# A change to a kernel

A Trainium2 kernel in Tile. Each change is traced through the code before it is run; then its result is given, and at the end why.

## The inputs

From the reference program:

~~~python
D_MODEL = 1024
BATCH = 1
SEQ = 1024
DEPTH = 1
H_R = 8
N_R = 64
C_R = H_R * N_R
DECAY_LORA = 64
AAA_LORA = 64
GATE_LORA = 128
RW_SIZES = (C_R, C_R, C_R, DECAY_LORA, AAA_LORA, GATE_LORA)
RW_COLS = sum(RW_SIZES)
LNX_EPS = 64e-5
H_M = 4
DK_M = 64
DV_M = 128
C_MQK = H_M * DK_M
C_MV = H_M * DV_M
ML_SIZES = (C_MQK, C_MQK, C_MV, C_MV, H_M, H_M)
ML_COLS = sum(ML_SIZES)
QK_CONV = 4
CHUNK = 64
GATE_CAP = 15.0
N_IN = RW_COLS + ML_COLS
D_MIX = C_R + C_MV
D_FF = 2816
FFN_CONV = 3
NORM_EPS = 1e-6
_first_inputs = first_inputs
_narrow_inputs = first_inputs
D_RNN = 1024
RNN_BLOCKS = 8
RNN_BLOCK_W = D_RNN // RNN_BLOCKS
CONV_W = 4
LRU_C = 8.0
N_HEADS = 8
QK_NOPE = 128
QK_ROPE = 64
QK_DIM = QK_NOPE + QK_ROPE
V_DIM = 128
Q_LORA = 256
KV_LORA = 256
ROPE_THETA = 10000.0
Q_BLOCK = 128
N_GROUPS = 8
EXPERTS_PER_GROUP = 8
N_EXPERTS = N_GROUPS * EXPERTS_PER_GROUP
TOP_K = 2
D_EXPERT = 256
MOE_BLOCK = 128
EPS = 1e-6
_drawn_inputs = setup_inputs
def setup_inputs(seed=0):
    out = dict(first_inputs(seed))
    for name, value in second_inputs(seed + 1).items():
        if name != "x":
            out[name + "_2"] = value
    return out
def setup_inputs(seed=0):
    import zlib
    import numpy as np
    out = dict(_drawn_inputs(seed))
    spreads = {}
    factors = {'conv_b_2': 7.234,
     'lru_ba_2': 64.0,
     'lru_bx_2': 64.0,
     'q_norm_g_2': 8.0,
     'kv_norm_g_2': 8.0,
     'qk_norm_q_g_2': 8.0,
     'qk_norm_k_g_2': 8.0,
     'router_bg_2': 64.0,
     'router_be_2': 64.0,
     'lru_wa_2': 4.461,
     'norm2_g_2': 4.715}
    for name, (base, spread) in spreads.items():
        noise = np.random.default_rng([zlib.crc32(name.encode()), seed]).standard_normal(out[name].shape)
        drawn = base * np.exp(spread * noise) if base else spread * noise
        out[name] = __import__('jax').numpy.asarray(drawn.astype(out[name].dtype))
    for name, factor in factors.items():
        out[name] = (out[name] * factor).astype(out[name].dtype)
    return out
~~~

## The kernel

This version passes the check below. Parts that the changes do not touch are left out, as marked.

~~~python
import numpy as np
from contextlib import ExitStack, contextmanager
import concourse.bass as bass
import concourse.tile as tile
import concourse.bacc as bacc
from concourse import mybir
F32 = mybir.dt.float32
F32R = mybir.dt.float32r
I32 = mybir.dt.int32
BF16 = mybir.dt.bfloat16
AF = mybir.ActivationFunctionType
OP = mybir.AluOpType
# ... lines 13 to 19 left out
EPS = 1e-6
# ... lines 21 to 29 left out
def _cols(*parts):
    out, at = [], 0
    for name, a in parts:
# ... lines 33 to 36 left out
        out.append(c)
# ... lines 38 to 44 left out
def _const(group, **arrays):
    out, at = [], 0
    for name, a in arrays.items():
# ... lines 48 to 51 left out
        out.append(a)
# ... lines 53 to 78 left out
        before=(np.arange(128)[None, :] > p),
# ... lines 80 to 89 left out
def layout(inp):
# ... lines 91 to 99 left out
    params.append(("router_b", np.concatenate([rb, np.zeros(56, rb.dtype)])))
    gq, gk = f["qk_norm_q_g_2"][0], f["qk_norm_k_g_2"][0]
    for n, g in (("q", gq), ("k", gk)):
        params.append(("gn" + n, g[:128]))
        params.append(("gr" + n, np.concatenate([g[128:160], g[160:192], g[160:192], g[128:160]])))
# ... lines 105 to 151 left out
class Bg:
    def __init__(self, gen):
        self.gen, self.live = gen, True
    def step(self):
        if not self.live:
            return None
        try:
            return next(self.gen)
# ... lines 160 to 166 left out
class Stream:
    def __init__(self, kern, pool, act, tag="w", kt=4, lag=2, bufs=3):
        self.k, self.pool, self.act, self.tag, self.kt, self.lag, self.bufs = kern, pool, act, tag, kt, lag, bufs
        self.jobs, self.tiles = [], []
# ... lines 171 to 175 left out
    def add(self, src, halves, evac, act=None):
        kc, m = src.shape[1], src.shape[2]
        first = len(self.tiles)
        for k in range(0, kc, self.kt):
            self.tiles.append((src[:, k:min(kc, k + self.kt)], min(kc, k + self.kt) - k, m))
        self.jobs.append((first, len(self.tiles) - first, m, halves, evac, act or self.act))
# ... lines 182 to 190 left out
    def split(self):
# ... lines 192 to 195 left out
        _, n, m = self.tiles[i]
# ... lines 197 to 202 left out
    def run(self):
        nc = self.k.nc
        j = 0
        while j < len(self.jobs):
            first, nt, m, halves, evac, (ah, al) = self.jobs[j]
            for hi, hf in enumerate(halves):
                ps = self.k.pg.tile([128, 512], F32, name="g", tag="g")
                n, total = 0, 3 * sum(self.tiles[first + t][1] for t in range(nt))
                for t in range(nt):
# ... lines 212 to 226 left out
                    if hi == len(halves) - 1:
                        del self.hl[first + t]
                        self.late.append([1, lambda: self.nsplit < len(self.tiles) and self.split()])
                self.late.append([self.lag, lambda e=evac, h=hf, p=ps, d=j + (hi == len(halves) - 1): (
# ... lines 231 to 235 left out
    def later(self, steps, fn):
        self.late.append([steps, fn])
    def step(self):
        try:
            return next(self.gen)
        except StopIteration:
            return None
    def until(self, job):
        while self.done < job and self.step() is not None:
            pass
class Kern:
    def __init__(self, nc, tc, I, ctx):
        self.nc, self.tc, self.I = nc, tc, I
# ... lines 249 to 253 left out
        for name, bufs in pools:
# ... lines 255 to 269 left out
        group, at, n = CST[name]
        return self.cst[group][:, at:at + n]
    def P(self, name, c=None):
        at, n = PCOLS[name]
        return self.pcol[:, at:at + n] if c is None else self.pcol[:, at + c:at + c + 1]
    def rsqrt(self, pool, y, t, tag="rs"):
        nc = self.nc
        u = pool.tile(list(t.shape), F32, name=tag + "u", tag=tag + "u")
        nc.vector.tensor_scalar(y.bitcast(I32), t.bitcast(I32), -0.5, 1597463007.0, op0=OP.mult, op1=OP.add)
        for _ in range(3):
            nc.vector.tensor_tensor(u, y, y, op=OP.mult)
            nc.vector.scalar_tensor_tensor(u, u, -0.5, t, op0=OP.mult, op1=OP.mult)
            nc.vector.scalar_tensor_tensor(y, u, 1.5, y, op0=OP.add, op1=OP.mult)
# ... lines 283 to 286 left out
    def norm_T(self, src, gname, HT, LT, pool, halves=(0, 1), pre=None, rows=None):
        nc = self.nc
        for half in halves:
            ss = pool.tile([128, 4], F32, name="ss")
            r = pool.tile([128, 4], F32, name="rr")
            xs = []
            for i in range(4):
# ... lines 294 to 296 left out
                nc.scalar.activation(junk, src[half * 4 + i], AF.Square, accum_out=ss[:, i:i + 1])
            nc.vector.tensor_scalar(ss, ss, 1.0 / D, EPS, op0=OP.mult, op1=OP.add)
            self.rsqrt(pool, r, ss)
            for i in range(4):
                x = pool.tile([128, D], F32, name="xs", bufs=4)
                nc.vector.tensor_scalar(x, src[half * 4 + i], r[:, i:i + 1], None, op0=OP.mult)
                xs.append(x)
                if rows is not None:
                    rows(half * 4 + i, x)
            for c in range(KC):
                ps = self.pm.tile([128, 4, 128], F32, name="tp", tag="m")
# ... lines 308 to 315 left out
    def weave(self, fg, bg, budget):
        wait = {id(g): 0 for g in fg}
        live = list(fg)
        owed = 0.0
        rounds = 0
        while live:
            rounds += 1
            for g in list(live):
                if wait[id(g)] > 0:
                    wait[id(g)] -= 1
                    continue
                try:
                    wait[id(g)] = (next(g) or 1) - 1
                except StopIteration:
                    live.remove(g)
            owed = min(owed, 0.0) + budget
            while bg is not None and owed > 0:
                t = bg.step()
                if t is None:
                    break
                owed -= t
        return rounds
    @staticmethod
    def drain(g):
        while True:
            try:
                next(g)
# ... lines 343 to 354 left out
    def headsum(self, src):
        nc = self.nc
        ps = self.pm.tile([128, 4, 2], F32, name="hs", tag="m")
# ... lines 358 to 360 left out
    def headbc(self, col):
# ... lines 362 to 365 left out
        ps = self.pm.tile([128, 4, 128], F32, name="hb", tag="m")
# ... lines 367 to 369 left out
    def rwkv_setup(self, ctx):
# ... lines 371 to 384 left out
        rp = self.rp = ctx.enter_context(tc.tile_pool(name="rwk", bufs=1))
# ... lines 386 to 399 left out
    def rwkv_s1(self, p, hf, rkv, U):
        nc, pm, rp = self.nc, self.pm, self.rp
        r, k, v = rkv
# ... lines 403 to 410 left out
        zps = pm.tile([128, 512], F32, name="z", tag="m")
# ... lines 412 to 417 left out
        aps = pm.tile([128, 512], F32, name="a", tag="m")
# ... lines 419 to 424 left out
        ss = rp.tile([128, 4, 2], F32, name="kss", bufs=1)
        nc.vector.tensor_scalar(ss, hs, 1e-24, None, op0=OP.max)
# ... lines 427 to 434 left out
        nc.gpsimd.tensor_tensor(rn, ss, self.mhalf.rearrange("p (a b) -> p a b", a=4), op=OP.pow)
# ... lines 436 to 475 left out
        ps = pm.tile([128, 8, 64], F32, name="vt", tag="m")
# ... lines 477 to 483 left out
        for g in range(2):
            cs = slice(4 * g, 4 * g + 4)
            ps = pm.tile([128, 4, 128], F32, name="bt", tag="m")
# ... lines 487 to 495 left out
        for g in range(2):
            cs = slice(4 * g, 4 * g + 4)
            gp = [pm.tile([128, 4, 128], F32, name=f"G{h}", tag="m") for h in range(2)]
# ... lines 499 to 528 left out
    def rwkv_inverse(self, A, AB, U):
        nc, pm, rp = self.nc, self.pm, self.rp
# ... lines 531 to 551 left out
        for g in range(8 // n):
# ... lines 553 to 558 left out
            def mm(lhs, rhs, nm):
                ps = pm.tile([128, n, 128], F32, name=nm, tag="m")
# ... lines 561 to 578 left out
    def rwkv_s2(self, p, hf, U, S):
        nc, pm, pc_, rp = self.nc, self.pm, self.pc, self.rp
# ... lines 581 to 615 left out
        y = W("y", tag="po")
# ... lines 617 to 621 left out
        sq = W("sq2", tag="po")
# ... lines 623 to 627 left out
        ss = rp.tile([128, 4, 2], F32, name="yss", bufs=1)
        rn = rp.tile([128, 4, 2], F32, name="yrn", bufs=1)
        nc.vector.tensor_scalar(ss, hs, 1.0 / 64, LNX_EPS, op0=OP.mult, op1=OP.add)
        nc.gpsimd.tensor_tensor(rn, ss, self.mhalf.rearrange("p (a b) -> p a b", a=4), op=OP.pow)
# ... lines 632 to 637 left out
        out = W("yo", tag="po")
# ... lines 639 to 656 left out
    def mlstm(self, mp, pmT, start, chunk):
        nc, pm, pc = self.nc, self.pm, self.pc
# ... lines 659 to 664 left out
        ps = pm.tile([128, 8, 64], F32, name="gt", tag="m")
# ... lines 666 to 669 left out
        for dst, at, j in ((ig, 0, 0), (z, 32, 4)):
# ... lines 671 to 681 left out
        for nm, src in (("lf", lf), ("ig", ig)):
            rows[nm] = rpool.tile([4, 1024], F32, name=nm + "r")
            for hf in range(2):
                ps = pm.tile([4, 4, 128], F32, name="gr", tag="m")
# ... lines 686 to 724 left out
        for nm, src in (("ib", ib), ("ws", wsa), ("em", m)):
            ps = pm.tile([128, 8, 4], F32, name="gc", tag="m")
# ... lines 727 to 736 left out
        big = bctx.enter_context(self.tc.tile_pool(name="mbig", bufs=1))
        qk = []
        for i in range(2):
# ... lines 740 to 742 left out
            qk.append(raw)
        qT, qS, kT = [], [], []
        cw = big.tile([128, 20], F32, name="cw")
        at = PCOLS["qk_conv_w"][0]
# ... lines 747 to 751 left out
        for i in range(4):
            f = 0.0625 if i < 2 else 0.5
            raw = qk[i]
            if i + 2 < 4:
# ... lines 756 to 758 left out
                qk.append(nx)
# ... lines 760 to 771 left out
            if i < 2:
                y = big.tile([128, 1024], F32, name=f"qs{i}")
                nc.gpsimd.tensor_tensor(y, x, SCb[:, i], op=OP.mult)
                qT.append(x)
                qS.append(y)
            else:
                kT.append(x)
# ... lines 779 to 789 left out
        nxt = fetch(0)
# ... lines 791 to 793 left out
        for c in range(8):
            tk = slice(c * 128, (c + 1) * 128)
            R1b, vraw, so = nxt
            if c < 7:
                nxt = fetch(c + 1)
            ps = pm.tile([128, 4, 128], F32, name="vt", tag="m")
# ... lines 800 to 823 left out
            if c < 7:
                ps = pm.tile([128, 2, 128], F32, name="kt", tag="m")
# ... lines 826 to 830 left out
            nd = [pc.tile([128, 2, 129], F32, name="nd", tag="ch", bufs=2) for _ in range(2)]
# ... lines 832 to 837 left out
            if c < 7:
                cp = pm.tile([128, 2, 129], F32, name="cs", tag="m")
# ... lines 840 to 849 left out
            ss = big.tile([128, 4], F32, name="mss", bufs=2)
# ... lines 851 to 858 left out
            for h in range(4):
                nc.scalar.activation(junk, nd[h % 2][:, h // 2, 0:128], AF.Square, scale=rec[:, h:h + 1],
                                     accum_out=ss[:, h:h + 1])
            nc.vector.tensor_scalar(ss, ss, 1.0 / 128, EPS, op0=OP.mult, op1=OP.add)
            self.rsqrt(big, rs, ss, "mrs")
# ... lines 864 to 872 left out
            ps = pm.tile([128, 4, 128], F32, name="ht", tag="m")
# ... lines 874 to 897 left out
    def load_T(self, pool, src, tag, bufs, rbufs=2):
# ... lines 899 to 904 left out
    def block1(self):
        nc, tc, I = self.nc, self.tc, self.I
# ... lines 907 to 909 left out
        with ExitStack() as c1:
# ... lines 911 to 913 left out
            with tc.tile_pool(name="nm", bufs=2) as nm:
                xt = []
                def pre(i):
                    x = nm.tile([128, 1024], F32, name="x", bufs=4)
                    nc.sync.dma_start(x, I["x"][i * 128:(i + 1) * 128])
                    xt.append(x)
# ... lines 920 to 926 left out
        with tc.tile_pool(name="wo", bufs=1) as wo, tc.tile_pool(name="mp", bufs=1) as mp:
            todo = []
            bg = Bg(self.w_out(wo, x1, todo))
            self.weave([self.mlstm(mp, pmT, bg.until, lambda *a: todo.append(a))], bg, 0.8)
            bg.until(True)
        self.ffn(x1)
        with tc.tile_pool(name="fin", bufs=2) as fp:
# ... lines 934 to 936 left out
            ss = fp.tile([128, 8], F32, name="ss", bufs=1)
            r = fp.tile([128, 8], F32, name="rr", bufs=1)
            for i in range(8):
                junk = fp.tile([128, 1024], F32, name="junk", bufs=1)
                nc.scalar.activation(junk, x1[i], AF.Square, accum_out=ss[:, i:i + 1])
            nc.vector.tensor_scalar(ss, ss, 1.0 / D, EPS, op0=OP.mult, op1=OP.add)
            self.rsqrt(fp, r, ss)
            for i in range(8):
                nc.vector.scalar_tensor_tensor(x1[i], x1[i], r[:, i:i + 1], g, op0=OP.mult, op1=OP.mult)
    def rwkv_all(self, ctx, st, wk, pmT):
        nc, I = self.nc, self.I
# ... lines 948 to 957 left out
        rkv = {}
        def rw_jobs(u):
            p, hf = units[u]
            for i, nm in enumerate("krv"):
                def ev(hf, ps, nm=nm):
                    t = rkv[u, nm] = rp.tile([128, 512], F32, name=nm + "T", bufs=2)
# ... lines 964 to 985 left out
        for t in range(9):
            fg = []
            if t > 0:
                fg.append(self.rwkv_s2(*units[t - 1], U.pop(t - 1), S[units[t - 1][0]]))
            if t < 8:
                U[t] = {}
                fg.append(self.rwkv_s1(*units[t], [rkv.pop((t, n)) for n in "rkv"], U[t]))
            self.weave(fg, st, 0.7)
# ... lines 994 to 996 left out
    def w_out(self, wo, x1, todo):
        nc, I = self.nc, self.I
        pend = []
        def add(tt, hf, p):
# ... lines 1001 to 1003 left out
            pend.append(lambda: nc.vector.tensor_tensor(xs, xs, p, op=OP.add))
# ... lines 1005 to 1013 left out
        for k in range(4):
# ... lines 1015 to 1018 left out
            ps.append((yh, yl) + W(k))
# ... lines 1020 to 1035 left out
    def ffn(self, x1):
        nc, tc, I = self.nc, self.tc, self.I
        with ExitStack() as c1:
            HT, LT = self.act_tiles()
            wk = c1.enter_context(tc.tile_pool(name="wk2", bufs=2))
            with tc.tile_pool(name="nm2", bufs=2) as nm:
# ... lines 1042 to 1072 left out
            for j in range(NJ):
                st.add(I["w_ffn_up"][j], (0, 1), ev_a(j))
                jobs.append(st.add(I["w_ffn_up"][NJ + j], (0, 1), ev_b(j)))
            for g in range(NJ // G):
                js = range(g * G, g * G + G)
                wd = []
                for j in js:
                    wd.append(self.load_T(fk, I["w_ffn_down"][j], "wd", G))
# ... lines 1081 to 1094 left out
    def colsum(self, ps, sq, parts, start, stop, at=0):
# ... lines 1096 to 1098 left out
    def block2(self):
        nc, tc, I = self.nc, self.tc, self.I
# ... lines 1101 to 1106 left out
        with ExitStack() as cp:
            self.psum(cp, ("pg", 3), ("pm", 5))
# ... lines 1109 to 1111 left out
            with tc.tile_pool(name="nm3", bufs=2) as nm:
# ... lines 1113 to 1118 left out
    def branches(self, act):
        nc, tc, I = self.nc, self.tc, self.I
        with ExitStack() as c1:
# ... lines 1122 to 1176 left out
            def gate(n, g, q, xh, xl, out):
                wh, wl = hs["w", n]
                ps = self.pm.tile([128, 512], F32, name="gps", tag="m")
# ... lines 1180 to 1184 left out
                a, s = W("la", 1, "xl"), th[0]
                nc.scalar.activation(a, th[0], AF.Exp, scale=col(0, n), bias=col(0, n))
                nc.scalar.activation(s, th[0], AF.Tanh, scale=col(1, n), bias=col(1, n))
                nc.scalar.activation(s, s, AF.Sqrt, scale=0.25)
                nc.vector.scalar_tensor_tensor(x, th[1], 1.0, x, op0=OP.add, op1=OP.mult)
                nc.vector.scalar_tensor_tensor(s, a, 1.0, s, op0=OP.add, op1=OP.mult)
                nc.vector.tensor_tensor(x, x, s, op=OP.mult)
                h = W("lh")
                nc.vector.tensor_tensor_scan(h, a, x, 0.0, op0=OP.mult, op1=OP.add)
                hs[n] = h
            def ev_y(n):
                def ev(hf, ps):
                    if hf == 0:
                        hs["y", n] = W("yy"), W("ty", 1, "xh")
                    cs = slice(hf * 512, hf * 512 + 512)
                    y, t = (z[:, cs] for z in hs["y", n])
                    nc.scalar.activation(y, ps, AF.Copy)
                    nc.scalar.activation(t, ps, AF.Square)
                    nc.gpsimd.tensor_scalar(t, t, 0.044715, 1.0, op0=OP.mult, op1=OP.add)
                    nc.gpsimd.tensor_tensor(t, t, y, op=OP.mult)
                    if hf == 1:
                        st.later(6, lambda: gelu(n))
                return ev
            def gelu(n):
                y, t = hs["y", n]
                nc.scalar.activation(t, t, AF.Tanh, scale=GELU_C)
                nc.vector.scalar_tensor_tensor(y, t, 1.0, y, op0=OP.add, op1=OP.mult)
                nc.vector.scalar_tensor_tensor(y, y, 0.5, hs.pop(n), op0=OP.mult, op1=OP.mult)
                self.split(y, GH[:, n], GL[:, n])
            for i in range(5):
                st.add(I["w_in_2"][i], (0, 1), ev_c(i))
            for n in range(8):
                st.add(I["w_in_2"][5 + n], (0, 1), ev_x(n))
                st.add(I["w_in_2"][13 + n], (0, 1), ev_y(n))
            def ev_b(n):
                def ev(hf, ps):
                    o = lp.tile([128, 512], F32, name="co", bufs=4)
                    nc.scalar.activation(o, ps, AF.Tanh, scale=0.5)
                    nc.gpsimd.tensor_scalar(o, o, 0.5, 0.5, op0=OP.mult, op1=OP.add)
                    nc.sync.dma_start(self.sbd[n][:, hf * 512:hf * 512 + 512], o)
                return ev
            def ev_a(n):
                def ev(hf, ps):
                    o = hs["ga", n, hf] = lp.tile([128, 512], F32, name="ga", tag="co", bufs=4)
                    nc.scalar.activation(o, ps, AF.Tanh, scale=0.5)
                    nc.gpsimd.tensor_scalar(o, o, 0.5, 0.5, op0=OP.mult, op1=OP.add)
                return ev
            def ev_o(n):
                def ev(hf, ps):
                    o = hs.pop(("ga", n, hf))
                    nc.vector.tensor_tensor(o, o, ps, op=OP.mult)
                    nc.sync.dma_start(self.mad[n][:, hf * 512:hf * 512 + 512], o)
                return ev
            for n in range(8):
                st.add(I["w_in_2"][29 + n], (0, 1), ev_b(n))
            for n in range(8):
                st.add(I["w_in_2"][21 + n], (0, 1), ev_a(n))
                st.add(I["w_rnn_o"][n], (0, 1), ev_o(n), (GH, GL))
            st.until(10 ** 6)
    def attention(self):
        nc, tc, I = self.nc, self.tc, self.I
        with ExitStack() as c1:
            self.psum(c1, ("ps", 2), ("pm", 2), ("pg", 1), ("po", 1))
            ap = self.ap = c1.enter_context(tc.tile_pool(name="att", bufs=1))
            R = lambda nm, n=8: ap.tile([128, n], F32, name=nm)
            big = lambda nm: ap.tile([128, 2, 1024], F32R, name=nm)
            self.cq = [big("cqH"), big("cqL")]
            self.ckv = [big("ckvH"), big("ckvL")]
            self.rq, self.rkv, self.kpss = R("rq"), R("rkv"), R("kpss")
            self.krd = ap.tile([128, 8, 128], F32, name="krd")
            self.tabq = ap.tile([128, 1024], F32, name="tabq")
            self.mask = ap.tile([128, 256], BF16, name="maskb")
            self.idb = ap.tile([128, 128], BF16, name="identb")
            nc.vector.tensor_copy(self.mask, self.C("mcaus"))
            nc.vector.tensor_copy(self.idb, self.ident)
            self.att_w = {}
            self.att_load(0)
            with tc.tile_pool(name="asetup", bufs=1) as sp:
                self.att_setup(sp)
            self.hp = c1.enter_context(tc.tile_pool(name="heads", bufs=2))
# ... lines 1265 to 1274 stand in the diff
        out.append((yield from g))
    def att_load(self, h):
        t = []
        for nm in ("w_uq", "w_ukv"):
            w = self.ap.tile([128, 2, 256], F32, name=nm, bufs=2)
            self.nc.sync.dma_start(w, self.I[nm][h])
            t.append(w)
        self.att_w[h] = t
    def att_setup(self, sp):
        nc, I = self.nc, self.I
        W = lambda nm, bufs=1, tag=None: sp.tile([128, 1024], F32, name=nm, tag=tag or nm, bufs=bufs)
        c = []
        for i in range(5):
            t = W("c", 5)
            nc.sync.dma_start(t, self.cqd[i])
            c.append(t)
        pos = sp.tile([128, 1024], I32, name="pos")
        src = I["positions_2"]
        nc.sync.dma_start(pos, bass.AP(tensor=src.tensor, offset=src.offset, ap=[[0, 128], [1, 1024]]))
        ang, n = W("ang"), W("turns")
        nc.vector.tensor_copy(ang, pos)
        nc.vector.tensor_scalar(ang, ang, self.C("freq"), None, op0=OP.mult)
        nc.vector.tensor_scalar(n, ang, 1 / (2 * np.pi), None, op0=OP.mult)
        nc.vector.tensor_scalar(n, n, MAGIC, None, op0=OP.add)
        nc.vector.tensor_scalar(n, n, MAGIC, None, op0=OP.subtract)
        for k in TWO_PI:
            nc.vector.scalar_tensor_tensor(ang, n, -k, ang, op0=OP.mult, op1=OP.add)
        base = W("rope", tag="turns")
        lo, hi = slice(0, 64), slice(64, 128)
        nc.scalar.activation(base[lo], ang[lo], AF.Sin, scale=0.5)
        nc.scalar.activation(base[hi], ang[hi], AF.Sin)
        nc.scalar.activation(base[lo], base[lo], AF.Square)
        nc.vector.tensor_scalar(base[lo], base[lo], -2.0, 1.0, op0=OP.mult, op1=OP.add)
        nc.vector.tensor_scalar(base[hi], base[hi], self.C("sign")[hi], None, op0=OP.mult)
        nc.vector.tensor_scalar(self.tabq, base, self.P("grq", 0), None, op0=OP.mult)
        tabk = W("tabk", tag="ang")
        nc.vector.tensor_scalar(tabk, base, self.P("grk", 0), None, op0=OP.mult)
        ss = sp.tile([128, 3, 8], F32, name="css")
        for j, (src, g, dst) in enumerate((((c[0], c[1]), "q_norm_g_2", self.cq), ((c[2], c[3]), "kv_norm_g_2", self.ckv),
                                           ((c[4],), None, None))):
            sq = []
            for t in src:
                q = W("sq", 2)
                nc.scalar.activation(q, t, AF.Square)
                sq.append(q)
            ps = self.pm.tile([128, 8], F32, name="cs", tag="m")
            for i in range(8):
                for k, q in enumerate(sq):
                    kp = 64 if g is None else 128
                    nc.tensor.matmul(ps[:, i:i + 1], lhsT=q[:kp, i * 128:i * 128 + 128], rhs=self.C("one")[:kp],
                                     start=k == 0, stop=k == len(sq) - 1)
            if g is None:
                nc.vector.tensor_copy(self.kpss, ps)
                continue
            nc.vector.tensor_scalar(ss[:, j], ps, 1.0 / 256, EPS, op0=OP.mult, op1=OP.add)
            self.rsqrt(sp, self.rq if j == 0 else self.rkv, ss[:, j])
            for k, t in enumerate(src):
                h = dst[0][:, k]
                nc.scalar.activation(h, t, AF.Copy, scale=self.P(g, k))
                nc.vector.scalar_tensor_tensor(dst[1][:, k], t, self.P(g, k), h.bitcast(F32), op0=OP.mult, op1=OP.subtract)
        t = c[4]
        nc.vector.tensor_tensor(t, t, tabk, op=OP.mult)
        for g in range(2):
            ps = self.pm.tile([128, 4, 128], F32, name="kr", tag="m")
            for i in range(4):
                a = (4 * g + i) * 128
                nc.tensor.matmul(ps[:, i], lhsT=t[:, a:a + 128], rhs=self.C("id2"), start=True, stop=True)
            nc.scalar.activation(self.krd[:, 4 * g:4 * g + 4], ps, AF.Copy)
    def att_prep(self, h):
        nc, hp, ap = self.nc, self.hp, self.ap
        wq, wkv = [], []
        for src, dst in zip(self.att_w.pop(h), (wq, wkv)):
            for nm in ("H", "L"):
                dst.append(ap.tile([128, 2, 256], F32R, name="w" + ("q" if dst is wq else "kv") + nm, bufs=1))
            self.split(src, *dst)
        if h < 7:
            self.att_load(h + 1)
        P2 = lambda nm: [hp.tile([128, 1024], F32R, name=nm + x) for x in "HL"]
        kn, kp, qn, qp = P2("kn"), P2("kp"), P2("qn"), P2("qp")
        V = [hp.tile([128, 8, 128], F32R, name="v" + x) for x in "HL"]
# ... lines 1355 to 1361 stand in the diff
            for j in range(2):
                n = 0
                for k in range(2):
                    for a, b in PASS:
# ... lines 1366 to 1372 stand in the diff
                nc.scalar.activation(junk[:, :128], ps[:, j, 0:128], AF.Square, accum_out=ss[:, i:i + 1])
                nc.scalar.activation(V[0][:, i], ps[:, j, 128:], AF.Copy, scale=r)
# ... lines 1375 to 1380 stand in the diff
        trot = hp.tile([128, 1024], F32, name="trot", bufs=1)
        for q in range(2):
            cs = slice(q * 512, q * 512 + 512)
            for c in range(2):
                ps = self.pg.tile([128, 512], F32, name="qps", tag="g")
                n = 0
                for k in range(2):
                    for a, b in PASS:
# ... lines 1389 to 1395 stand in the diff
                    nc.scalar.activation(sq[:, cs], ps, AF.Square)
                    nc.vector.scalar_tensor_tensor(qn[1][:, cs], ps, g, qn[0][:, cs].bitcast(F32),
                                                   op0=OP.mult, op1=OP.subtract)
                else:
                    nc.vector.tensor_tensor(trot[:, cs], ps, self.tabq[:, cs], op=OP.mult)
# ... lines 1401 to 1421 stand in the diff
                             start=False, stop=True)
        yield 1
        qs = hp.tile([128, 8], F32, name="qs")
        nc.vector.tensor_tensor(t1, qss, self.rq, op=OP.mult)
        nc.vector.tensor_tensor(t1, t1, self.rq, op=OP.mult)
        nc.vector.tensor_scalar(t1, t1, 1.0 / 192, EPS, op0=OP.mult, op1=OP.add)
        self.rsqrt(hp, qs, t1)
        nc.vector.scalar_tensor_tensor(qs, qs, 192.0 ** -0.5, self.rq, op0=OP.mult, op1=OP.mult)
        for src, dst, g in ((kraw, kn, True), (kr, kp, False)):
            for q in range(2):
# ... lines 1432 to 1438 stand in the diff
                    g_ = self.P("gnk", 0)
                    nc.scalar.activation(dst[0][:, cs], ps, AF.Copy, scale=g_)
                    nc.vector.scalar_tensor_tensor(dst[1][:, cs], ps, g_, dst[0][:, cs].bitcast(F32),
                                                   op0=OP.mult, op1=OP.subtract)
# ... lines 1443 to 1448 stand in the diff
        kn, kp, qn, qp, V, qs = kq
        pend = None
        PASS = ((0, 0), (0, 1), (1, 0))
        def scores(p, j):
            t = 2 * p + j
            w = (2 * p + 2) * 128
            tk = slice(t * 128, t * 128 + 128)
            ps = self.ps.tile([128, 1024], F32, name="S", tag="s")
            for c0 in range(0, w, 512):
                c1 = min(w, c0 + 512)
                o = ps[:, c0:c1]
                n = 0
                for a, b in PASS:
                    for q, k in ((qn, kn), (qp, kp)):
                        nc.tensor.matmul(o, lhsT=q[a][:, tk], rhs=k[b][:, c0:c1], start=n == 0,
                                         stop=n == 5 and c1 < w)
                        n += 1
                if c1 == w:
                    m = w - 256 if j == 0 else w - 128
                    nc.tensor.matmul(ps[:, m:w], lhsT=self.idb, rhs=self.mask[:, :w - m], start=False, stop=True)
            st = hp.tile([128, 4], F32, name="sst", bufs=4)
            nc.vector.tensor_reduce(st[:, 0:1], ps[:, :w], axis=AX.X, op=OP.max)
            nc.vector.scalar_tensor_tensor(st[:, 1:2], st[:, 0:1], -1.0, qs[:, t:t + 1], op0=OP.mult, op1=OP.mult)
            P = hp.tile([128, 1024], F32, name="P", bufs=4)
            nc.scalar.activation(P[:, :w], ps[:, :w], AF.Exp, scale=qs[:, t:t + 1], bias=st[:, 1:2],
                                 accum_out=st[:, 2:3])
            nc.vector.reciprocal(st[:, 3:4], st[:, 2:3])
            nc.gpsimd.tensor_scalar(P[:, :w], P[:, :w], st[:, 3:4], None, op0=OP.mult)
            return P
        def values(p, Ps):
            ops = self.po.tile([128, 256], F32, name="ops", tag="o")
            late = []
            for k in range(p + 1):
                ps = self.pm.tile([128, 2, 2, 128], F32, name="pt", tag="m")
                for i in range(2):
                    for j in range(2):
                        a = (2 * k + i) * 128
                        nc.tensor.transpose(ps[:, i, j], Ps[j][:, a:a + 128], self.ident)
                pt = [hp.tile([128, 2, 256], F32R, name="pt" + x, bufs=3) for x in "HL"]
                src = ps.rearrange("p i j t -> p i (j t)")
                nc.scalar.activation(pt[0], src, AF.Copy)
                nc.vector.tensor_tensor(pt[1], src, pt[0].bitcast(F32), op=OP.subtract)
                late.append((k, pt))
                if len(late) > 1:
                    acc(ops, *late.pop(0), p)
                yield 1
            acc(ops, *late.pop(0), p)
            o = hp.tile([128, 256], F32, name="oev", bufs=2)
            nc.scalar.activation(o, ops, AF.Copy)
            nc.sync.dma_start(self.oTd[h][:, p * 256:p * 256 + 256], o)
        def acc(ops, k, pt, p):
            for i in range(2):
                for n, (a, b) in enumerate(PASS):
                    nc.tensor.matmul(ops, lhsT=V[a][:, 2 * k + i], rhs=pt[b][:, i], start=k == 0 and i == 0 and n == 0,
                                     stop=k == p and i == 1 and n == 2)
        last = None
        for p in range(4):
            Ps = []
            for j in range(2):
                Ps.append(scores(p, j))
                yield 1
            if last is not None:
                yield from values(*last)
            last = (p, Ps)
        yield from values(*last)
    def merge(self):
        nc, tc, I = self.nc, self.tc, self.I
        self.x2p = self.ctx.enter_context(tc.tile_pool(name="x2p", bufs=1))
        self.x2 = [self.x2p.tile([128, 1024], F32, name=f"x2_{i}") for i in range(8)]
        for i in range(8):
            nc.sync.dma_start(self.x2[i], self.fbd[i])
        with ExitStack() as c1:
            self.psum(c1, ("pg", 4), ("pm", 4))
            mp = c1.enter_context(tc.tile_pool(name="mrg", bufs=1))
            M = [mp.tile([128, 8, 1024], F32R, name="M" + x) for x in "HL"]
            with ExitStack() as c2:
                op = c2.enter_context(tc.tile_pool(name="oT", bufs=1))
                O = [op.tile([128, 8, 1024], F32R, name="O" + x) for x in "HL"]
                wk = c2.enter_context(tc.tile_pool(name="wk4", bufs=2))
                for h in range(8):
# ... lines 1529 to 1537 left out
                nxt = {0: fetch(0)}
                def ev(n):
                    def f(hf, ps):
                        if hf == 0 and n < 7:
                            nxt[n + 1] = fetch(n + 1)
                        ma, sb = nxt[n]
# ... lines 1544 to 1551 left out
            with tc.tile_pool(name="wo2", bufs=1) as wp:
                for hf in range(2):
                    cs = slice(hf * 512, hf * 512 + 512)
                    parts = []
                    for k in range(8):
# ... lines 1557 to 1561 left out
                        parts.append((M[0][:, k], M[1][:, k], h, l))
# ... lines 1563 to 1565 left out
    def moe_tables(self):
        nc, tc = self.nc, self.tc
        self.tab = self.dram.tile([NBLK * CAP * 64, 4], I32, name="tab")
        with tc.tile_pool(name="tabi", bufs=1) as tp:
# ... lines 1570 to 1573 left out
    def router(self):
        nc, tc, I = self.nc, self.tc, self.I
        self.u2d = self.dram.tile([T, D], F32, name="u2d")
        with ExitStack() as c1:
            self.psum(c1, ("pg", 4), ("pm", 4))
            rp = c1.enter_context(tc.tile_pool(name="rt", bufs=1))
# ... lines 1580 to 1590 left out
            with tc.tile_pool(name="nm4", bufs=2) as nm:
# ... lines 1592 to 1595 left out
                for half in range(2):
# ... lines 1597 to 1606 left out
                    pt = self.pm.tile([128, 4, 72], F32, name="lgt", tag="m")
# ... lines 1608 to 1611 left out
    def route(self, rp, lg):
# ... lines 1613 to 1653 left out
        for o in (o1, o2):
            a = V(f"A{len(A)}", 8, 8, 8)
            tt(a, og[:, :, :, None].to_broadcast([128, 8, 8, 8]), o[:, :, None, :].to_broadcast([128, 8, 8, 8]), op=OP.mult)
            A.append(a.rearrange("p t g j -> p t (g j)"))
# ... lines 1658 to 1663 left out
        rk = self.pm.tile([128, 8, 64], F32, name="rank", tag="m")
        for i in range(8):
            nc.tensor.matmul(rk[:, i], lhsT=self.C("before"), rhs=S[:, i], start=True, stop=False)
            nc.tensor.matmul(rk[:, i], lhsT=self.C("ones"), rhs=run[:, i], start=False, stop=True)
        cnt = self.pm.tile([64, 1], F32, name="cnt", tag="m")
# ... lines 1669 to 1682 left out
        slot = rp.tile([128, 8, 2], I32, name="slot")
# ... lines 1684 to 1699 left out
        for i in range(8):
            for k in range(2):
# ... lines 1702 to 1707 left out
                prev.append(d)
    def moe(self, out):
        nc, tc, I = self.nc, self.tc, self.I
        self.yb = self.dram.tile([2 * T, D], F32, name="yb")
        with ExitStack() as c1:
            self.psum(c1, ("py", 1), ("pg", 2), ("pm", 4))
# ... lines 1714 to 1757 left out
        with tc.tile_pool(name="fin2", bufs=3) as fp:
# ... lines 1759 to 1765 left out
    def moe_load(self, src):
        t = []
        for i, s in enumerate((src[0][:, 0:2048], src[0][:, 2048:4096], src[1])):
            w = self.mp.tile([128, 2048], F32, name="wraw", bufs=5)
            self.nc.sync.dma_start(w, s)
            t.append(w)
# ... lines 1772 to 1793 left out
    def moe_xT(self, x):
# ... lines 1795 to 1797 left out
        for g in range(2):
            ps = self.pm.tile([128, 4, CAP], F32, name="xt", tag="m")
# ... lines 1800 to 1821 left out
    def moe_hT(self, h):
# ... lines 1823 to 1825 left out
        ps = self.pm.tile([128, 2, CAP], F32, name="ht", tag="m")
# ... lines 1827 to 1841 left out
    def moe_out(self, ps, row):
# ... lines 1843 to 1850 left out
        if self.scat is not None:
            self.scat.append(d)
    def moe_rest(self):
        nc, tc, mp, I = self.nc, self.tc, self.mp, self.I
# ... lines 1855 to 1857 left out
        at = mp.tile([64, nb], F32, name="atf")
# ... lines 1859 to 1863 left out
        ps = self.pm.tile([64, 2], F32, name="lp", tag="m")
        nc.tensor.matmul(ps[:, 0:1], lhsT=self.C("before")[:64, :64], rhs=n, start=True, stop=True)
# ... lines 1866 to 1893 left out
def build(nc, tc, I, out):
    with ExitStack() as ctx:
# ... lines 1896 to 1900 left out
        with ExitStack() as c1:
            k.psum(c1, ("pg", 2), ("pm", 2), ("pc", 1))
# ... lines 1903 to 1909 left out
    arrays, I = {}, {}
    for name, a in layout(inputs).items():
        a = arrays[f"in_{name}_dram"] = np.ascontiguousarray(a)
        I[name] = nc.dram_tensor(f"in_{name}_dram", a.shape, mybir.dt.from_np(a.dtype), kind="ExternalInput").ap()
# ... lines 1914 to 1918 left out
~~~

## The check

Each version is built for the chip and then run in the instruction-level simulator with its race detector on. The run must end, and the outputs must be finite and agree with the reference within bounds. A version can fail by a data race, a semaphore race, a deadlock, NaN or inf, wrong values, a read of memory that it has not written, or a refusal by the build. The simulator fills memory that was never written with NaN and refuses most reads of bytes that still belong to an earlier tile. Tile gives a tile its slot at its first write; tiles of one tag take their slots in the order in which the code first writes them, while other ready work may be reordered; a deadlock over slots is found when the kernel is built.

## Change 1, to the kernel above

~~~diff
--- before.py
+++ after.py
@@ -1265,10 +1265,15 @@
             kq = self.drain(self.att_prep(0))
             for h in range(8):
                 nxt = []
-                fg = [self.att_head(h, kq)]
-                if h < 7:
-                    fg.append(self.collect(self.att_prep(h + 1), nxt))
-                self.weave(fg, None, 0)
+                prep = self.collect(self.att_prep(h + 1), nxt) if h < 7 else iter(())
+                owed = 0.0
+                for _ in self.att_head(h, kq):
+                    owed += 0.62
+                    if owed >= 1:
+                        owed -= 1
+                        next(prep, None)
+                for _ in prep:
+                    pass
                 kq = nxt[0] if nxt else None
     @staticmethod
     def collect(g, out):
@@ -1355,7 +1360,6 @@
         kraw = hp.tile([128, 8, 128], F32, name="kraw", bufs=1)
         ss = hp.tile([128, 8], F32, name="hss")
         junk = hp.tile([128, 512], F32, name="hjunk", bufs=1)
-        yield 1
         PASS = ((0, 0), (0, 1), (1, 0))
         for t in range(0, 8, 2):
             ps = self.pg.tile([128, 2, 256], F32, name="kv", tag="g")
@@ -1366,7 +1370,6 @@
                         nc.tensor.matmul(ps[:, j], lhsT=self.ckv[a][:, k, (t + j) * 128:(t + j + 1) * 128],
                                          rhs=wkv[b][:, k], start=n == 0, stop=n == 5)
                         n += 1
-            yield 1
             for j in range(2):
                 i = t + j
                 r = self.rkv[:, i:i + 1]
@@ -1375,6 +1378,21 @@
                 nc.vector.scalar_tensor_tensor(V[1][:, i], ps[:, j, 128:], r, V[0][:, i].bitcast(F32),
                                                op0=OP.mult, op1=OP.subtract)
             nc.vector.tensor_copy(kraw[:, t:t + 2], ps[:, :, 0:128])
+            yield 1
+        t1 = hp.tile([128, 8], F32, name="kt1")
+        inv = hp.tile([128, 8], F32, name="kinv")
+        kn_s = hp.tile([128, 8], F32, name="kns")
+        nc.vector.tensor_tensor(t1, ss, self.rkv, op=OP.mult)
+        nc.vector.tensor_tensor(t1, t1, self.rkv, op=OP.mult)
+        nc.vector.tensor_tensor(t1, t1, self.kpss, op=OP.add)
+        nc.vector.tensor_scalar(t1, t1, 1.0 / 192, EPS, op0=OP.mult, op1=OP.add)
+        self.rsqrt(hp, inv, t1)
+        nc.vector.tensor_tensor(kn_s, inv, self.rkv, op=OP.mult)
+        kr = hp.tile([128, 8, 128], F32, name="krot", bufs=1)
+        for i in range(8):
+            nc.gpsimd.tensor_scalar(kraw[:, i], kraw[:, i], kn_s[:, i:i + 1], None, op0=OP.mult)
+        for i in range(8):
+            nc.gpsimd.tensor_scalar(kr[:, i], self.krd[:, i], inv[:, i:i + 1], None, op0=OP.mult)
         qss = self.po.tile([128, 8], F32, name="qss", tag="o")
         sq = hp.tile([128, 1024], F32, name="qsq", bufs=1)
         sqr = hp.tile([64, 1024], F32, name="qsr", bufs=1)
@@ -1389,7 +1407,6 @@
                         nc.tensor.matmul(ps, lhsT=wq[b][:, k, c * 128:c * 128 + 128], rhs=self.cq[a][:, k, cs],
                                          start=n == 0, stop=n == 5)
                         n += 1
-                yield 1
                 if c == 0:
                     g = self.P("gnq", 0)
                     nc.scalar.activation(qn[0][:, cs], ps, AF.Copy, scale=g)
@@ -1401,21 +1418,7 @@
                     nc.scalar.activation(sqr[:, cs], ps[:64], AF.Square)
                     nc.scalar.activation(qp[0][:, cs], trot[:, cs], AF.Copy)
                     nc.gpsimd.tensor_tensor(qp[1][:, cs], trot[:, cs], qp[0][:, cs].bitcast(F32), op=OP.subtract)
-        t1 = hp.tile([128, 8], F32, name="kt1")
-        inv = hp.tile([128, 8], F32, name="kinv")
-        kn_s = hp.tile([128, 8], F32, name="kns")
-        nc.vector.tensor_tensor(t1, ss, self.rkv, op=OP.mult)
-        nc.vector.tensor_tensor(t1, t1, self.rkv, op=OP.mult)
-        nc.vector.tensor_tensor(t1, t1, self.kpss, op=OP.add)
-        nc.vector.tensor_scalar(t1, t1, 1.0 / 192, EPS, op0=OP.mult, op1=OP.add)
-        self.rsqrt(hp, inv, t1)
-        nc.vector.tensor_tensor(kn_s, inv, self.rkv, op=OP.mult)
-        yield 1
-        kr = hp.tile([128, 8, 128], F32, name="krot", bufs=1)
-        for i in range(8):
-            nc.gpsimd.tensor_scalar(kraw[:, i], kraw[:, i], kn_s[:, i:i + 1], None, op0=OP.mult)
-        for i in range(8):
-            nc.gpsimd.tensor_scalar(kr[:, i], self.krd[:, i], inv[:, i:i + 1], None, op0=OP.mult)
+                yield 1
         for i in range(8):
             nc.tensor.matmul(qss[:, i:i + 1], lhsT=sq[:, i * 128:i * 128 + 128], rhs=self.C("one"), start=True, stop=False)
             nc.tensor.matmul(qss[:, i:i + 1], lhsT=sqr[:, i * 128:i * 128 + 128], rhs=self.C("one")[:64],
@@ -1432,7 +1435,6 @@
                 ps = self.pg.tile([128, 4, 128], F32, name="ktp", tag="g")
                 for i in range(4):
                     nc.tensor.transpose(ps[:, i], src[:, 4 * q + i], self.ident)
-                yield 1
                 cs = slice(q * 512, q * 512 + 512)
                 ps = ps.rearrange("p a b -> p (a b)")
                 if g:
@@ -1443,6 +1445,7 @@
                 else:
                     nc.scalar.activation(dst[0][:, cs], ps, AF.Copy)
                     nc.vector.tensor_tensor(dst[1][:, cs], ps, dst[0][:, cs].bitcast(F32), op=OP.subtract)
+                yield 1
         return kn, kp, qn, qp, V, qs
     def att_head(self, h, kq):
         nc, hp = self.nc, self.hp
~~~

### Trace

1. The hunks in order.
 - Driver: `weave` over head h and prep h+1 becomes a hand loop with `owed += 0.62`. It touches only the order in which code is written.
 - `att_prep` start: one `yield 1` goes.
 - kv loop: the yield moves from before the evacuation of `ps` (pool pg, tag "g") to after it.
 - The block `t1`, `inv`, `kn_s`, `kr` (tags kt1, kinv, kns, krot) moves ahead of the q loop, and its inner yield goes.
 - q loop: the yield moves after the evacuation.
 - `ktp` loop: the yield moves after the evacuation.
 - No tile is added, so no space sum changes.

2. Driver protocol. `collect` does `out.append((yield from g))`, so `nxt` is filled only when prep runs out. `next(prep, None)` tolerates an exhausted generator, and `for _ in prep: pass` always finishes it. At h = 7, `iter(())` gives nothing, `nxt` stays empty and `kq` is None, with no head after it. For h < 7 `nxt[0]` is the six-tuple. Closed.

3. Step counts. Head yields: `scores` gives 2 per p, so 8; `values` gives p+1, so 1+2+3+4 = 10; total 18. The order is p0: 1,2; p1: 3,4; values(0): 5; p2: 6,7; values(1): 8,9; p3: 10,11; values(2): 12,13,14; values(3): 15 to 18. Prep yields: kv 4, q 4, one after the qss matmuls, `ktp` 4; total 13. 18 × 0.62 = 11.16 gives 11 calls during the head, and the tail runs in the closing loop.

4. Is every name in the moved block defined and written by then? `t1` reads `ss`, whose eight columns come from `accum_out=ss[:, i:i + 1]` for t = 0, 2, 4, 6, all before the block. `self.rkv`, `self.kpss` and `self.krd` come from `att_setup`. `kraw` has been filled by the four `tensor_copy` calls. `kr` reads `krd` and `inv`. All are written first, under those names. Closed.

5. Does the q loop overwrite anything the block produced and that is needed later? The q loop binds `q, cs, c, ps, n, k, a, b, g`; none is `t1`, `inv`, `kn_s`, `kr` or `kraw`. Later `t1` is rewritten from `qss` after `rsqrt(hp, inv, t1)` has read it, as before. The loop `for src, dst, g in ((kraw, kn, True), (kr, kp, False))` reads the scaled `kraw` and `kr`. The same values reach the transposes. Closed.

6. Engines. GpSimd scales `kraw` and `krd`, both SBUF; the Trainium skill's PSUM page bars only PSUM from it. The `[128, 1]` scalars are in SBUF. The cross-engine edges DVE `kraw` copy to GpSimd scale to PE transpose are followed from the tile accesses. All the DVE two-input operations in the block start at partition 0, so no quadrant mismatch arises.

7. Pool pg, tag "g", one slot. Each `ps` is now written and evacuated within one segment. In the kv tile, group j=0 ends (n == 5) before group j=1 starts with n == 0, so the `has_written` clear of the second start leaves finished data alone. `att_head` uses the ps, pm and po pools only, so no head tile competes for "g". Closed.

8. Tags with one buffer in hp (kraw, hjunk, krot, qsq, qsr, trot) and in ap (wqH and the rest). Each has one generation per head. Prep h+1 starts after prep h was written in full, so every reader of the earlier generation stands earlier in code. krot now gets its first write at call 5 instead of after the q loop; the previous krot's last reader is a `ktp` transpose of prep h, already written. No cycle.

9. Two-buffer tags that the head takes from prep: kn, kp, qn, qp, v, qs. Head h reads generation h while prep h+1 writes generation h+1, and generation h-1's last readers are in head h-1, earlier in code. Two slots suffice. `att_w.pop(h+1)` finds its entry because prep h ran `att_load(h + 1)`. Closed.

10. Pool po, tag "o", one slot, shared by `qss` and `ops`. Calls 1–4 cover kv, 5–8 the moved block and q loop, 9 the qss matmuls, and 10 starts with the read `tensor_tensor(t1, qss, self.rq)`. Call 9 falls at head yield 15 (14 × 0.62 = 8.68, 15 × 0.62 = 9.30). Call 10 falls at head yield 17 (9.92 at 16, 10.54 at 17).
 At yield 15 values(3) has done k=0 without an `acc`. Then k=1 runs `acc` for k=0, the first write of `ops(3)`, before qss is read in code. Could that deadlock?

11. Following it. Order of first writes: ops(2), qss, ops(3). ops(2) is copied out before yield 15, so qss gets the slot. ops(3) waits until the read of `qss` is done. That read needs the qss matmuls, `t1` and `self.rq`; the matmuls need `sq` and `sqr`, which come from "g" tiles. None of these needs ops(3).
 Work on DVE ahead of the read in code is `pt[1]` for k=1 and k=2. The k=2 one needs PE transposes that stand after the blocked `acc`. With strict code order on PE and DVE this would close a cycle: acc, transposes k=2, `pt[1]`, qss read, acc. The scheduler, however, may place other ready work first. The k=2 transposes need P (written) and a pm slot, freed by the k=0 and k=1 evacuations; the `pt` tags have three slots for k = 0, 1, 2. The qss read is itself ready without them. So a way forward exists, and no slot needed for it is held by ops(3).

12. Correction of scope: the old interleave wrote qss at round 11 and read it at round 12, with only values(2) k=0 between, so this nesting is new. It still closes, because qss's release hangs on nothing behind ops(3). From k=3 on, `pt` needs the k=0 slot freed by `acc` k=0, which follows once qss is released.

13. PSUM data in that slot. qss column groups finish one by one (`start=True` then `stop=True`), and ops starts with `start=k == 0 and i == 0 and n == 0` after the release, clearing the bits of its bank. The two lifetimes do not overlap, so no partial sum is lost.

14. Weighing. Arithmetic, operands and tile counts are unchanged; only order moves. The riskiest new access is the first write of `ops(3)` between the write and read of `qss` in the single po slot. It closes with `nc.vector.tensor_tensor(t1, qss, self.rq, op=OP.mult)`, which depends only on prep's own work and may be scheduled ahead of the waiting matmul. What doubt remains is a slot deadlock at build. The forecast is a pass.

Verdict before the run: it passes the check (chance of passing: 85 in 100).

### Result

The version deadlocked.

~~~text
DeadlockException: Deadlock detected!
Tile ops_17006 (needed by I-17041, InstMatmult from kernel.py::1505) is waiting for a slot of tag 'o' of pool 'po' (bufs=1); all of that tag's slots are held by qss_16860.
If the tiles on a line above must be live at the same time, raise bufs= for their tag or give some of them another tag.
  line 1918, in kernel: with tile.TileContext(nc) as tc:
~~~

## Trying a fix

Step 10 found the nesting; step 11 wrongly cleared it. ops_17006 is ops(3), and I-17041 at line 1505 is its first `acc`. It needs the one slot of 'o' from qss_16860, whose read stands behind the `yield 1`. The patch puts write and read of `qss` in one segment.

~~~diff
--- before.py
+++ after.py
@@ -1424,5 +1424,4 @@
             nc.tensor.matmul(qss[:, i:i + 1], lhsT=sqr[:, i * 128:i * 128 + 128], rhs=self.C("one")[:64],
                              start=False, stop=True)
-        yield 1
         qs = hp.tile([128, 8], F32, name="qs")
         nc.vector.tensor_tensor(t1, qss, self.rq, op=OP.mult)
~~~

Call 9 still falls at head yield 15, after the copy out of ops(2) and before the first write of ops(3). It now holds the `qss` matmuls, their only read and the first `ktp` group, so no `ops` write stands inside the life of `qss`. Prep has 12 yields. The `ktp` work moves earlier, but its tile in "g" is evacuated before the next yield. No tile is added; a second slot deadlock seems unlikely. Chance of passing: 92 in 100.

The patched version passed the check.

The run confirms that with write and read of `qss` in one segment the build orders all instructions and the outputs agree; the patched version was not run on a chip. It does not show why no ready work overtook the blocked `acc`. The patch cures the fault and keeps the rest of the change. It gives up one interleaving point: no head code stands between the `qss` matmuls and their reader.

## Why change 1 failed

The deciding fact is that tag "o" of pool `po` has one slot, held until the last access of its tile. It comes from `self.psum(c1, ("ps", 2), ("pm", 2), ("pg", 1), ("po", 1))` and from the message. Step 10 has the counts for the nesting.

The likely closing chain is the one in step 11, from the blocked `acc` through the k=2 transposes and `pt[1]` to the `qss` reader. The message does not print this chain.

Before the change, `weave` put only `values(2)` k=0 between the write and the read of `qss`, and that step has no `acc`.

On a chip. The build stops while the instructions are being ordered, so no program exists and nothing reaches a chip.

The trace in hindsight. Step 11 went wrong. Steps 10 and 12 had the counts and the nesting right, and step 11 even wrote out the cycle: "acc, transposes k=2, `pt[1]`, qss read, acc". It then dismissed it with "The scheduler, however, may place other ready work first". That took it as given that the k=2 transposes, or the `qss` reader, would overtake the blocked `acc`. Nothing printed promises it. Step 12's "qss's release hangs on nothing behind ops(3)" leaves out the code order on TensorE and VectorE that step 11 had just set out, and step 14 rests on the same assumption.

Step 12 also noted that the earlier interleave had no `acc` in that gap, which marked the protection that had been lost. The counts of step 3 hold: 18 head yields, 13 prep yields, 11 calls during the head.

The pass of the patched version bears this out. It leaves the ninth call at head yield 15, between the copy out of ops(2) and the first write of ops(3), and only closes the gap before the reader.

To carry over. When a change alters how two generators interleave, list for each tag they share whether the first write of a new tile now falls in code before the last access of the tiles that hold all the tag's slots. With one buffer that is a single tile. Treat such nesting as a deadlock risk, and do not close it on the hope that ready work is reordered around the blocked instruction.
